# A change to a kernel

A Trainium2 kernel in Tile for eight cores. Each change is traced through the code before it is run; then its result is given, and at the end why.

## The inputs

From the reference program:

~~~python
D_MODEL = 1024
BATCH = 1
SEQ = 512
DEPTH = 1
DA_HEADS = 8
DA_DK = 64
DA_DV = 2 * DA_DK
Q_BLOCK = 128
ML_HEADS = 4
ML_DK = 128
ML_DV = 256
ML_CHUNK = 128
CONV_K = 4
PEER_HEADS = 8
PEER_TOPK = 16
N_KEYS = 128
N_EXPERTS = N_KEYS * N_KEYS
PEER_DKEY = 128
PEER_CHUNK = 128
DA_QK_W = DA_HEADS * 2 * DA_DK
DA_V_W = DA_HEADS * DA_DV
ML_QK_W = ML_HEADS * ML_DK
ML_V_W = ML_HEADS * ML_DV
IN_SIZES = (DA_QK_W, DA_QK_W, DA_V_W, ML_QK_W, ML_QK_W, ML_V_W, ML_V_W,
            ML_HEADS, ML_HEADS, D_MODEL, D_MODEL)
IN_W = sum(IN_SIZES)
ALPHA = (2 * DEPTH) ** 0.25
BETA = (8 * DEPTH) ** -0.25
LN_EPS = 1e-5
kernel_name = "hybrid_diffattn_mlstm_peer_deepnorm_adaln"
~~~

The reference program's inputs, by name, type and shape, before any split over the cores:

~~~text
x: bfloat16 [1, 512, 1024]
c: bfloat16 [1, 1024]
w_ada: bfloat16 [1, 1024, 6144]
b_ada: bfloat16 [1, 6144]
w_in: bfloat16 [1, 1024, 8200]
b_if: bfloat16 [1, 2, 4]
conv_w: bfloat16 [1, 4, 1024]
conv_b: bfloat16 [1, 1024]
da_lambda: bfloat16 [1, 4, 64]
da_subln_g: bfloat16 [1, 128]
ml_norm_g: bfloat16 [1, 1024]
w_br_attn: bfloat16 [1, 1024, 1024]
w_br_mlstm: bfloat16 [1, 1024, 1024]
w_out: bfloat16 [1, 1024, 1024]
ln1_g: bfloat16 [1, 1024]
ln1_b: bfloat16 [1, 1024]
peer_wq: bfloat16 [1, 1024, 1024]
peer_keys: bfloat16 [1, 2, 128, 64]
peer_u: bfloat16 [1, 16384, 1024]
peer_v: bfloat16 [1, 16384, 1024]
ln2_g: bfloat16 [1, 1024]
ln2_b: bfloat16 [1, 1024]
~~~

## The kernel

This version passes the check below. Parts that the changes do not touch are left out, as marked.

~~~python
import math
import numpy as np
import ml_dtypes
import concourse.bass as bass
from concourse import mybir
F32 = mybir.dt.float32
BF = mybir.dt.bfloat16
U32 = mybir.dt.uint32
A = mybir.ActivationFunctionType
O = mybir.AluOpType
X = mybir.AxisListType.X
DBG = None
WARM = 10
WARM2 = 9
U0 = 0
T = 512
D = 1024
G8 = [list(range(8))]
AX = ("core_a", "core_b", "hbm")
ALPHA = 2.0 ** 0.25
EPS = 1e-5
NEG = -1.0e30
OFF = dict(daq=0, dak=1024, dav=2048, mlq=3072, mlk=3584, mlv=4096, mlo=5120,
           mli=6144, mlf=6148, ga=6152, gm=7176)
def input_shard_spec():
    return {
        "peer_u": (None, AX, None),
        "peer_v": (None, AX, None),
    }
# ... lines 30 to 43 left out
CAND = [(0, 16), (1, 8), (2, 5), (3, 4), (4, 3), (5, 2), (6, 2), (7, 2)] + [(j, 1) for j in range(8, 16)]
def kernel(tc, ins, outs):
    nc = tc.nc
    V, S, P, PE = nc.vector, nc.scalar, nc.gpsimd, nc.tensor
    out = outs[0]
    def dump(name, ap):
        if DBG is None:
            return
        t = nc.dram_tensor("dbg_" + name, list(ap.shape), ap.dtype)
        nc.sync.dma_start(t[tuple(slice(None) for _ in ap.shape)], ap)
        DBG["dbg_" + name] = 1
# ... lines 55 to 61 left out
    ORD = mybir.DependencyInfo(mybir.DependencyClass.NoSync, mybir.DependencyReason.SCHED_ONLY)
    mm_i = [0]
    SYNC = mybir.DependencyInfo(mybir.DependencyClass.Sync, mybir.DependencyReason.DATA)
    bulk = []
    def load(dst, src, lag=4):
        d = nc.sync.dma_start(out=dst, in_=src)
        if len(bulk) >= lag:
            tc.add_manual_dep(d.ins, bulk[-lag].ins.name, SYNC, reason="bound the queue")
        bulk.append(d)
    def small(dst, src):
        nc.sync.dma_start(out=dst, in_=src)
    def evac(dst, src):
        mm_i[0] += 1
        if mm_i[0] % 2:
            S.copy(dst, src)
        else:
            V.tensor_copy(dst, src)
    cur = {}
    def open_cc(dsts):
        cur["ctx"] = tc.collective(replica_groups=G8, shared_outs=dsts, sems=len(dsts))
        cur["cc"] = cur["ctx"].__enter__()
        cur["sems"] = list(cur["cc"].sems)
    def close_cc():
        cur["ctx"].__exit__(None, None, None)
    def gather(dst, src, pat="R p f -> S p R f"):
        cc, recv = cur["cc"], cur["sems"].pop(0)
        inc = cc.remote_dma_broadcast_einops(dst, src, remote_sem=recv, repeat=pat)
        cc.wait_inc(recv, inc, acquire=[dst])
    def a2a(dst, src, pat="R P S F -> S P R F"):
        cc, recv = cur["cc"], cur["sems"].pop(0)
        inc = cc.remote_dma_broadcast_einops(dst, src, remote_sem=recv, rearrange=pat)
        cc.wait_inc(recv, inc, acquire=[dst])
    with (
        tc.sbuf_pool(name="keep", bufs=1) as kp,
# ... lines 96 to 99 left out
        tc.tile_pool(name="drm", bufs=1, space=bass.MemoryType.DRAM) as drm,
    ):
        def mm_t(bf=False):
            return psm.tile([128, 1024], BF, name="mm") if bf else psm.tile([128, 512], F32, name="mm")
        def tr_t():
            return pst.tile([128, 1024], BF, name="tr")
        def sm_t():
            return pss.tile([128, 512], F32, name="sm")
        cb = kp.tile([128, 384], BF, name="cb")
        cf = kp.tile([128, 512], F32, name="cf")
        cint = kp.tile([128, 178], U32, name="cint")
        cvec = kp.tile([128, 8], BF, name="cvec")
        onesb = kp.tile([1, 512], BF, name="onesb")
        negb = kp.tile([1, 128], BF, name="negb")
        onesf = kp.tile([128, 128], F32, name="onesf")
        mhalf = kp.tile([128, 8], F32, name="mhalf")
# ... lines 116 to 119 left out
        ones2 = kp.tile([2, 1], BF, name="ones2")
# ... lines 121 to 123 left out
        eps2 = kp.tile([1, 2], F32, name="eps2")
        V.memset(eps2[:, 0:1], 0.0)
        V.memset(eps2[:, 1:2], EPS)
        ident, maskN, maskT = (cb[:, i * 128:(i + 1) * 128] for i in range(3))
        identf, triu, pairf, quadf = (cf[:, i * 128:(i + 1) * 128] for i in range(4))
        iota7 = cint[:, 0:128]
        code50 = cint[:, 128:178]
        xres = kp.tile([128, 512], BF, name="xres")
        lnr = kp.tile([128, 2, 512], BF, name="lnr")
        lnq = kp.tile([128, 2, 256], BF, name="lnq")
        kn = kp.tile([128, 2, 64], BF, name="kn")
        uT = kp.tile([128, 4, 8, 512], BF, name="uT")
        def u_load(g, lag=2):
            d = nc.sync.dma_start_transpose(out=uT[:, g], in_=ins["peer_u"][0, g * 512:(g + 1) * 512, :])
            tc.add_manual_dep(d.ins, bulk[-lag].ins.name, SYNC, reason="bound the queue")
            bulk.append(d)
        def warm(n):
            wps = mm_t()
            for _ in range(n):
                PE.matmul(wps[:, 0:384], lhsT=ident, rhs=cb[:, 0:384], start=True, stop=True)
        def rsqrt(dst, src):
            P.tensor_tensor(dst, src, mhalf[0:src.shape[0], 0:src.shape[1]], op=O.pow)
        with tc.sbuf_pool(name="ph1", bufs=1) as p1, tc.sbuf_pool(name="ph1b", bufs=2) as p1b:
            wada_src = ins["w_ada"][0].rearrange("(p k) n -> p k n", p=128)
            xs = p1.tile([128, 4, D], BF, name="xs")
            def load_x(tb):
                nc.sync.dma_start(out=xs[:, tb], in_=ins["x"][0, tb * 128:(tb + 1) * 128, :])
            load_x(0)
            load_x(1)
            wada1 = p1.tile([128, 8, 256], BF, name="wada1")
            nc.sync.dma_start(out=wada1[:], in_=wada_src[:, :, bass.ds(pid * 256, 256)])
            bada = p1.tile([6, 128], BF, name="bada")
# ... lines 156 to 160 left out
            wn_ = p1.tile([128, 2, D], BF, name="wn")
            wnb = p1.tile([128, 8, 2], BF, name="wnb")
            wn = wn_[:].rearrange("p a d -> p (a d)").rearrange("p (k c) -> p k c", k=8)
            wt = {}
            def load_w(nm, idx):
                wt[nm] = p1.tile([128, 8, 128], BF, name="w_" + nm)
                load(wt[nm][:], win[:, :, bass.ds(idx * 128 + OFF[nm], 128)], 3)
# ... lines 168 to 173 left out
            cwr = p1.tile([4, 256], BF, name="cwr")
            small(cwr[:, 0:128], ins["conv_w"][0, :, bass.ds(head * 128, 128)])
            small(cwr[:, 128:256], ins["conv_w"][0, :, bass.ds(head * 128 + 512, 128)])
            cbr = p1.tile([1, 256], BF, name="cbr")
            small(cbr[:, 0:128], ins["conv_b"][:, bass.ds(head * 128, 128)])
            small(cbr[:, 128:256], ins["conv_b"][:, bass.ds(head * 128 + 512, 128)])
            bif = p1.tile([128, 2], BF, name="bif")
# ... lines 181 to 186 left out
            lamt = p1.tile([128, 256], BF, name="lamt")
            small(lamt[:], ins["da_lambda"][0].rearrange("a b -> (a b)").partition_broadcast(128))
            grow = p1.tile([2, 128], BF, name="grow")
# ... lines 190 to 192 left out
            cf32 = p1.tile([128, 8], F32, name="cf32")
            th = p1.tile([128, 8], F32, name="cth")
# ... lines 195 to 198 left out
            shl = p1.tile([128, 8, 2], BF, name="shl")
            V.tensor_copy(shl[:, :, 0], th[:])
            V.tensor_sub(shl[:, :, 1], th[:], shl[:, :, 0])
            mods = {nm: kp.tile([128, 8, nj], F32, name=nm) for nm, nj in [("mod1", 2), ("mod2", 4)]}
            yaall = kp.tile([128, 8, 64], BF, name="yaall")
            ymall = kp.tile([128, 8, 128], BF, name="ymall")
            gall = kp.tile([128, 8, 2, 64], BF, name="gall")
            gall_f = gall[:].rearrange("p r a t -> p r (a t)")
            open_cc([mods["mod1"][:]])
            def ada(w, nj, j0, nm):
# ... lines 209 to 214 left out
                modc = p1.tile([128, nj], F32, name=nm + "c")
# ... lines 216 to 224 left out
            sc1p = kp.tile([128, 8], F32, name="sc1p")
            V.tensor_scalar_add(sc1p[:], mod1[:, 8:16], 1.0)
            xh = xs
            acc3 = p1.tile([128, 2], F32, name="acc3")
            sq3 = p1b.tile([128, D], BF, name="p0")
            ag4 = p1.tile([128, 4, 2], F32, name="ag4")
            rs4 = p1.tile([128, 4], F32, name="rs4")
            for tb in range(3):
                st = p1b.tile([128, 2, 6], F32, name="st")
# ... lines 234 to 248 left out
            hT = p1.tile([128, 8, T], BF, name="hT")
# ... lines 250 to 266 left out
            wada2 = p1.tile([128, 8, 512], BF, name="xs")
            for hh in range(2):
                load(wada2[:, hh * 4:(hh + 1) * 4], wada_src[:, hh * 4:(hh + 1) * 4, bass.ds(pid * 512 + 2048, 512)])
            wg = p1.tile([128, 8, 256], BF, name="wg")
# ... lines 271 to 286 left out
            def load_d(nm, every=0):
                wD[nm] = w16p.tile([128, 8, D], BF, name="w16")
                src = ins[nm][0].rearrange("(k p) n -> p k n", p=128)
                for hh in range(8):
                    load(wD[nm][:, hh:hh + 1], src[:, hh:hh + 1])
                    if every and smalls:
                        small(*smalls.pop(0))
            load_d("w_br_attn")
            load_d("w_br_mlstm")
            load_d("w_out", 1)
            def zT(nm):
                ps = mm_t()
                for k in range(8):
                    PE.matmul(ps[:], lhsT=wt[nm][:, k, :], rhs=hT[:, k, :], start=(k == 0), stop=(k == 7))
                return ps
            z_sched = tc.manual_schedule(engines={mybir.EngineType.PE, mybir.EngineType.Pool})
            z_sched.__enter__()
            gif = p1.tile([128, 4, 2], F32, name="gif")
            gps = sm_t()
            mlq_ps = mm_t()
            for k in range(8):
                for tb in range(4):
# ... lines 309 to 311 left out
            biff = p1.tile([128, 2], F32, name="biff")
            V.tensor_copy(biff[:], bif[:])
            V.tensor_tensor(gif[:], gif[:], biff[:].unsqueeze(1).to_broadcast([128, 4, 2]), op=O.add)
            gi, gf = gif[:, :, 0], gif[:, :, 1]
            ab = p1.tile([128, 4], F32, name="ab")
# ... lines 317 to 319 left out
            lf = p1.tile([128, 4], F32, name="lf")
            V.scalar_tensor_tensor(lf[:], gf, 0.0, ab[:], op0=O.min, op1=O.subtract)
            ex = p1.tile([128, 4], F32, name="ex")
# ... lines 323 to 325 left out
            for nm in ["mlq", "mlk"]:
                ps = mlq_ps if nm == "mlq" else zT(nm)
                pre = pre_[nm] = p1.tile([128, 515], BF, name="pre_" + nm)
                V.memset(pre[:, 0:3], 0.0)
                S.copy(pre[:, 3:515], ps[:])
            cw_ps = mm_t()
            for i in range(2):
                PE.matmul(cw_ps[:, i * 5:i * 5 + 4], lhsT=cwr[:, i * 128:(i + 1) * 128], rhs=ident[0:4, 0:4], start=True, stop=True)
                PE.matmul(cw_ps[:, i * 5 + 4:i * 5 + 5], lhsT=cbr[:, i * 128:(i + 1) * 128], rhs=ident[0:1, 0:1], start=True, stop=True)
            cwc = p1.tile([128, 10], F32, name="cwc")
            V.tensor_copy(cwc[:], cw_ps[:, 0:10])
            def conv(nm, ci):
                pre = pre_[nm]
                cv = p1.tile([128, 512], F32, name="cv") if ci else p1b.tile([128, 512], F32, name="p0")
                c = lambda j: cwc[:, ci * 5 + j:ci * 5 + j + 1]
                if ci == 0:
                    V.tensor_scalar(cv[:], pre[:, 0:512], c(0), c(4), op0=O.mult, op1=O.add)
                    for j in range(1, 4):
                        V.scalar_tensor_tensor(cv[:], pre[:, j:j + 512], c(j), cv[:], op0=O.mult, op1=O.add)
                else:
                    P.tensor_scalar(cv[:], pre[:, 0:512], c(0), c(4), op0=O.mult, op1=O.add)
                    for j in range(1, 4):
                        cj = p1.tile([128, 512], F32, name="cj")
                        P.tensor_scalar_mul(cj[:], pre[:, j:j + 512], c(j))
                        P.tensor_tensor(cv[:], cv[:], cj[:], op=O.add)
                return cv
            def silu(nm, cv):
                tq = p1b.tile([128, 512], F32, name="p1")
                S.activation(tq[:], cv[:], A.Tanh, scale=0.5)
                qkT[nm] = p1.tile([128, 512], BF, name="T_" + nm)
                V.scalar_tensor_tensor(qkT[nm][:], tq[:], 1.0, cv[:], op0=O.add, op1=O.mult)
            cvk = conv("mlk", 1)
            cvq = conv("mlq", 0)
            qT = p1.tile([128, 512], BF, name="qT")
            kT = p1.tile([128, 512], BF, name="kT")
            ps = zT("daq")
            S.mul(qT[:], ps[:], 0.125)
            ps = zT("dak")
            S.copy(kT[:], ps[:])
            cum = sm_t()
            PE.matmul(cum[:, 0:4], lhsT=triu, rhs=lf[:], start=True, stop=False)
            PE.matmul(cum[:, 0:4], lhsT=onesf[:], rhs=ex[:], start=False, stop=True)
            cc_ = p1.tile([128, 4], F32, name="cc_")
            V.tensor_sub(cc_[:], gi, cum[:, 0:4])
            bsb = p1.tile([128, 4], F32, name="bsb")
            V.tensor_sub(bsb[:], gi, cc_[:])
            yaT = p1.tile([128, 8, 64], BF, name="yaT")
            ymT = p1.tile([128, 8, 128], BF, name="ymT")
            P.memset(ymT[:, :, 64:128], 0.0)
            ssq = p1.tile([128, 8], F32, name="ssq")
            s0s = p1.tile([128, 4], F32, name="s0s")
            def scores(qb):
                n = 128 * (qb + 1)
                pr, sm1 = [], None
                for m in range(2):
                    sc = mm_t()
                    PE.matmul(sc[:, 0:n], lhsT=qT[m * 64:(m + 1) * 64, qb * 128:(qb + 1) * 128], rhs=kT[m * 64:(m + 1) * 64, 0:n], start=True, stop=False)
                    PE.matmul(sc[:, n - 128:n], lhsT=ident, rhs=maskN, start=False, stop=True)
                    mx = p1b.tile([128, 1], F32, name=f"mx{m}")
                    V.tensor_reduce(mx[:], sc[:, 0:n], axis=X, op=O.max, negate=True)
                    p = p1b.tile([128, 512], F32, name=f"p{m}")
                    if m == 0:
                        acc = s0s[:, qb:qb + 1]
                    else:
                        sm1 = p1b.tile([128, 1], F32, name="sm1")
                        acc = sm1[:]
                    S.activation(p[:, 0:n], sc[:, 0:n], A.Exp, bias=mx[:], accum_out=acc)
                    pr.append(p)
                return pr, sm1
            a_ins = {}
            def attend_a(qb, pr, sm1):
                n = 128 * (qb + 1)
                V.reciprocal(sm1[:], sm1[:])
                V.tensor_scalar(sm1[:], sm1[:], s0s[:, qb:qb + 1], nlam[:], op0=O.mult, op1=O.mult)
                a = p1b.tile([128, 512], BF, name="a")
                a_ins[qb] = V.scalar_tensor_tensor(a[:, 0:n], pr[1][:, 0:n], sm1[:], pr[0][:, 0:n], op0=O.mult, op1=O.add)
                return a
            def attend_t(qb, a):
                n = 128 * (qb + 1)
                tp = tr_t()
                for kb in range(qb + 1):
                    PE.transpose(tp[:, kb * 128:(kb + 1) * 128], a[:, kb * 128:(kb + 1) * 128], ident)
                aT = p1.tile([128, n], BF, name=f"aT{qb}")
                S.copy(aT[:, 0:n], tp[:, 0:n])
                return aT
            def attend_v(qb, aT):
                for kb in range(qb + 1):
                    PE.matmul(oda[:, qb * 128:(qb + 1) * 128], lhsT=aT[:, kb * 128:(kb + 1) * 128], rhs=vda[:, kb, :], start=(kb == 0), stop=(kb == qb))
            def attend_sq(qb):
                junk = p1b.tile([128, 128], BF, name="junk")
                S.activation(junk[:, 0:128], oda[:, qb * 128:(qb + 1) * 128], A.Square, accum_out=ssq[:, qb:qb + 1])
            vml = p1.tile([128, 4, 129], BF, name="vml")
            vda = p1.tile([128, 4, 128], BF, name="vda")
            V.memset(vml[:, :, 128:129], 1.0)
            def values(tb):
                ps = mm_t()
                for k in range(8):
                    PE.matmul(ps[:, 0:256], lhsT=hT[:, k, tb * 128:(tb + 1) * 128], rhs=wn[:, k, :], start=(k == 0), stop=(k == 7))
                S.copy(vml[:, tb, 0:128], ps[:, 0:128])
                S.copy(vda[:, tb, :], ps[:, 128:256])
            chl = p1.tile([128, 2, 4], BF, name="chl")
            V.tensor_copy(chl[:, 0], cc_[:])
            V.tensor_sub(chl[:, 1], cc_[:], chl[:, 0])
            crow = sm_t()
            for tb in range(4):
                for hl in range(2):
                    PE.matmul(crow[0:1, tb * 128:(tb + 1) * 128], lhsT=chl[:, hl, tb:tb + 1], rhs=ident, start=(hl == 0), stop=(hl == 1))
            lp = p1.tile([128, 2], F32, name="lp")
            ljunk = p1.tile([128, 2, 64], F32, name="ljunk")
# ... lines 435 to 437 left out
            nlam = p1.tile([128, 1], F32, name="nlam")
            lpe = p1.tile([128, 2], F32, name="lpe")
# ... lines 440 to 442 left out
            crs = p1b.tile([128, 512], F32, name="p0")[0:1]
            S.copy(crs[:], crow[0:1, :])
            Mr = p1.tile([1, 512], F32, name="Mr")
            V.tensor_tensor_scan(Mr[:], crs[:], crs[:], 0.0, op0=O.max, op1=O.max)
            Mhl = p1.tile([1, 2, 512], BF, name="Mhl")
# ... lines 448 to 456 left out
            to = p1.tile([128, 512], BF, name="to")
            sgo = p1.tile([128, 512], BF, name="sgo")
# ... lines 459 to 463 left out
            for tb in range(4):
                for hl in range(2):
                    PE.matmul(emp[:, tb:tb + 1], lhsT=Mhl[:, hl, tb * 128:(tb + 1) * 128], rhs=onesb[0:1, 0:1], start=(hl == 0), stop=(hl == 1))
            emt = p1.tile([128, 4], F32, name="emt")
            V.tensor_add(emt[:], bsb[:], emp[:, 0:4])
            S.activation(emt[:], emt[:], A.Exp, scale=-1.0)
            bps = mm_t()
            for hl in range(2):
                PE.matmul(bps[:], lhsT=negb[:], rhs=Mhl[:, hl, :], start=(hl == 0), stop=(hl == 1))
            PT = p1.tile([128, 4, 512], BF, name="PT")
            Es = []
            for j in range(4):
                n = 512 - 128 * j
                E = p1.tile([128, n], F32, name=f"E{j}")
                S.activation(E[:], bps[:, j * 128:512], A.Exp, bias=cc_[:, j:j + 1])
                P.affine_select(out=E[:, 0:128], in_=E[:, 0:128], pattern=[[1, 128]], compare_op=O.is_ge, fill=0.0, base=0, channel_multiplier=-1)
                Es.append(E)
            def pt_block(j):
                n = 512 - 128 * j
                sp = mm_t()
                PE.matmul(sp[:, 0:n], lhsT=qkT["mlk"][:, j * 128:(j + 1) * 128], rhs=qkT["mlq"][:, j * 128:512], start=True, stop=True)
                pti = V.scalar_tensor_tensor(PT[:, j, j * 128:512], sp[:, 0:n], 0.25 * 128 ** -0.5, Es[j][:], op0=O.mult, op1=O.mult)
                if j == 1:
                    tc.add_manual_dep(pti.ins, a_ins[3].ins.name, ORD, reason="vector order")
            values(2)
            gates = p1.tile([128, 8, 2, 64], BF, name="gates")
            def gate_z(i):
                ps = mm_t()
                for k in range(8):
                    PE.matmul(ps[:], lhsT=wg[:, k, i * 128:(i + 1) * 128], rhs=hT[:, k, :], start=(k == 0), stop=(k == 7))
                S.activation(gates[:, :, i, :], ps[:].rearrange("p (s t) -> p s t", s=8), A.Tanh, scale=0.5)
# ... lines 495 to 501 left out
            gml = p1.tile([128, 2], F32, name="gml")
            gmp = emp
            PE.matmul(gmp[:, 8:10], lhsT=grow[:], rhs=ident[0:2, 0:2], start=True, stop=True)
            V.tensor_scalar_mul(gml[:, 0:1], gmp[:, 8:9], 0.5)
            V.tensor_scalar_mul(gml[:, 1:2], gmp[:, 9:10], 0.8)
# ... lines 507 to 513 left out
            nq = p1.tile([128, 4], F32, name="nq")
            def num(tb):
                nu = mm_t()
                for j in range(tb + 1):
                    PE.matmul(nu[:, 0:129], lhsT=PT[:, j, tb * 128:(tb + 1) * 128], rhs=vml[:, j, :], start=(j == 0), stop=(j == tb))
                nums.append(nu)
                junk = p1b.tile([128, 128], BF, name="junk")
                S.activation(junk[:, 0:128], nu[:, 0:128], A.Square, accum_out=ssq[:, 4 + tb:5 + tb])
                V.tensor_copy(nq[:, tb:tb + 1], nu[:, 128:129])
                yb = p1.tile([128, 128], BF, name=f"yb{tb}")
                V.tensor_copy(yb[:], nu[:, 0:128])
                ybs.append(yb)
            def den():
                V.scalar_tensor_tensor(nq[:], nq[:], -1.0, nq[:], op0=O.mult, op1=O.max)
                V.tensor_max(nq[:], nq[:], emt[:])
                V.scalar_tensor_tensor(nq[:], nq[:], 0.5 * EPS, nq[:], op0=O.mult, op1=O.mult)
                V.scalar_tensor_tensor(nq[:], ssq[:, 4:8], 1.0 / 256, nq[:], op0=O.mult, op1=O.add)
                V.tensor_copy(dhl[:, 0], nq[:])
                V.tensor_sub(dhl[:, 1], nq[:], dhl[:, 0])
            dhl = p1.tile([128, 2, 4], BF, name="dhl")
# ... lines 534 to 540 left out
                attend_v(qb, aT[qb])
            for qb in range(4):
                attend_sq(qb)
            sa = p1.tile([128, 4], F32, name="sa")
            V.scalar_tensor_tensor(s0s[:], s0s[:], EPS, s0s[:], op0=O.mult, op1=O.mult)
            V.scalar_tensor_tensor(sa[:], ssq[:, 0:4], 1.0 / 128, s0s[:], op0=O.mult, op1=O.add)
            rsqrt(sa[:], sa[:])
            for tb in range(4):
                PE.transpose(tpm[:, tb * 128:(tb + 1) * 128], ybs[tb][:], ident)
            V.tensor_mul(ymT[:, :, 0:64], tpm[:, 0:512].rearrange("p (s t) -> p s t", s=8), sgo[:].rearrange("p (s t) -> p s t", s=8))
            dn = mm_t()
            for tb in range(4):
                PE.matmul(dn[0:2, tb * 128:(tb + 1) * 128], lhsT=dhl[:, :, tb], rhs=ident, start=True, stop=True)
            S.copy(ymT[0:2, :, 64:128], dn[0:2, :].rearrange("p (s t) -> p s t", s=8))
            a2a(ymall[:], ymT[:])
            m2hl = p1.tile([128, 2, 32], BF, name="m2hl")
            V.tensor_copy(m2hl[:, 0], mod2)
            V.tensor_sub(m2hl[:, 1], mod2, m2hl[:, 0])
            rows = kp.tile([128, 3, 512], F32, name="rows")
            gt2q = kp.tile([128, 256], F32, name="gt2q")
            def mod_row(q):
                rp = mm_t()
                for dh in range(2):
                    for j in range(4):
                        for hl in range(2):
                            c = q * 8 + dh * 4 + j
                            PE.matmul(rp[dh * 64:(dh + 1) * 64, j * 128:(j + 1) * 128], lhsT=m2hl[:, hl, c:c + 1].to_broadcast([128, 64]), rhs=ident,
                                      start=(hl == 0), stop=(hl == 1))
                S.activation(rows[:, q, :], rp[:], A.Identity, scale=(0.5 if q == 0 else 1.0), bias=(1.0 if q == 2 else 0.0))
            tp = tr_t()
            for qb in range(4):
                yb = p1.tile([128, 128], BF, name=f"ya{qb}")
                V.tensor_scalar_mul(yb[:], oda[:, qb * 128:(qb + 1) * 128], sa[:, qb:qb + 1])
                PE.transpose(tp[:, qb * 128:(qb + 1) * 128], yb[:], ident)
            V.tensor_scalar_mul(yaT[:].rearrange("p s t -> p (s t)"), tp[:, 0:512], gml[:, 1:2])
            a2a(yaall[:], yaT[:])
            mod_row(0)
            close_cc()
            ymv = ymall[:].rearrange("p (a b) c -> p a b c", b=2)
            rp = sm_t()
            for r in range(8):
                PE.matmul(rp[0:64, r // 2:r // 2 + 1], lhsT=ymall[0:2, r, 64:128], rhs=ones2[:], start=(r % 2 == 0), stop=(r % 2 == 1))
            rn = kp.tile([64, 4], F32, name="rn")
            V.tensor_copy(rn[:], rp[0:64, 0:4])
            rsqrt(rn[:], rn[:])
            rhl = kp.tile([64, 2, 4], BF, name="rhl")
            V.tensor_copy(rhl[:, 0], rn[:])
            V.tensor_sub(rhl[:, 1], rn[:], rhl[:, 0])
            load_d("peer_wq", 1)
            u_load(3, 4)
            mod_row(1)
            mod_row(2)
            rp = mm_t()
            for dq in range(4):
                for j in range(2):
                    for hl in range(2):
                        c = 24 + dq * 2 + j
                        PE.matmul(rp[dq * 32:(dq + 1) * 32, j * 128:(j + 1) * 128], lhsT=m2hl[:, hl, c:c + 1].to_broadcast([128, 32]), rhs=ident,
                                  start=(hl == 0), stop=(hl == 1), tile_position=(0, dq * 32))
            S.copy(gt2q[:], rp[:, 0:256])
            rb = mm_t()
            for h in range(4):
                for hl in range(2):
                    PE.matmul(rb[:, h * 64:(h + 1) * 64], lhsT=rhl[:, hl, h:h + 1].to_broadcast([64, 128]), rhs=ident[0:64, 0:64], start=(hl == 0), stop=(hl == 1))
            ymn = kp.tile([128, 8, 64], BF, name="ymn")
            V.tensor_tensor(ymn[:].rearrange("p (a b) t -> p a b t", b=2), ymv[:, :, :, 0:64],
                            rb[:, 0:256].rearrange("p (a t) -> p a t", a=4).unsqueeze(2).to_broadcast([128, 4, 2, 64]), op=O.mult)
        with tc.sbuf_pool(name="ph2b", bufs=4, reuse_waits="tile") as p2b, tc.sbuf_pool(name="ph2", bufs=1, reuse_waits="tile") as p2:
            def proj(w, act):
                ps = mm_t()
                for j in range(8):
                    for r in range(8):
                        PE.matmul(ps[:, j * 64:(j + 1) * 64], lhsT=w[:, r, j * 128:(j + 1) * 128], rhs=act[:, r, :], start=(r == 0), stop=(r == 7))
                return ps
            gate4 = gall[:].rearrange("p (a g) b t -> p a g b t", g=2)
            pa = proj(wD["w_br_attn"], yaall)
            ya_ = p2.tile([128, 8, 64], F32, name="ya_")
            V.scalar_tensor_tensor(ya_[:].rearrange("p (a b) t -> p a b t", b=2), gate4[:, :, 0], 1.0, pa[:].rearrange("p (a b t) -> p a b t", a=4, b=2), op0=O.add, op1=O.mult)
            ym_ = p2.tile([128, 8, 64], F32, name="ym_")
            yT = p2.tile([128, 8, 64], BF, name="yT")
            for jh in range(2):
                js = slice(jh * 4, jh * 4 + 4)
                pm = mm_t()
                for j in range(4):
                    for r in range(8):
                        PE.matmul(pm[:, j * 64:(j + 1) * 64], lhsT=wD["w_br_mlstm"][:, r, (jh * 4 + j) * 128:(jh * 4 + j + 1) * 128], rhs=ymn[:, r, :], start=(r == 0), stop=(r == 7))
                ymi = V.scalar_tensor_tensor(ym_[:, js].rearrange("p (a b) t -> p a b t", b=2), gate4[:, jh * 2:jh * 2 + 2, 1], 1.0, pm[:, 0:256].rearrange("p (a b t) -> p a b t", a=2, b=2), op0=O.add, op1=O.mult)
                if jh:
                    tc.add_manual_dep(ymi.ins, yti.ins.name, SYNC, reason="order")
                yti = V.tensor_add(yT[:, js], ya_[:, js], ym_[:, js])
            po = mm_t()
            for kh in range(2):
                for dh in range(2):
                    for k in range(kh * 4, kh * 4 + 4):
                        PE.matmul(po[dh * 64:(dh + 1) * 64, :], lhsT=yT[:, k, :], rhs=wD["w_out"][:, k, dh * 512:(dh + 1) * 512], start=(k == 0), stop=(k == 7))
            scr = p2.tile([128, 512], F32, name="scr")
            def lnorm(dst, src, nm, g, b, fill=0, avg=pairf, st=None):
                if st is None:
                    st = p2.tile([128, 6], F32, name=nm + "st")
                    V.bn_stats(st[:], src)
                ag = p2.tile([128, 2], F32, name=nm + "ag")
                V.bn_aggr(ag[:], st[:])
                V.scalar_tensor_tensor(ag[:, 1:2], ag[:, 0:1], ag[:, 0:1], ag[:, 1:2], op0=O.mult, op1=O.add)
                pp = sm_t()
                warm(fill)
                PE.matmul(pp[:, 0:2], lhsT=onesf[0:1, :], rhs=eps2[:], start=True, stop=False)
                PE.matmul(pp[:, 0:2], lhsT=avg, rhs=ag[:], start=False, stop=True)
                mu = p2.tile([128, 2], F32, name=nm + "mu")
                V.tensor_copy(mu[:], pp[:, 0:2])
                var = p2.tile([128, 1], F32, name=nm + "var")
                V.scalar_tensor_tensor(var[:], mu[:, 0:1], mu[:, 0:1], mu[:, 1:2], op0=O.mult, op1=O.subtract, reverse1=True)
                rsqrt(var[:], var[:])
                sc = scr[:, 0:src.shape[1]]
                V.scalar_tensor_tensor(sc, src, mu[:, 0:1], g, op0=O.subtract, op1=O.mult)
                V.scalar_tensor_tensor(dst, sc, var[:], b, op0=O.mult, op1=O.add)
            keysT = p2.tile([128, 128], BF, name="keysT")
            tp = tr_t()
            PE.transpose(tp[:, 0:128], kn[:].rearrange("n a d -> n (a d)"), ident)
            V.tensor_copy(keysT[:], tp[:, 0:128])
            u1 = p2.tile([128, 512], F32, name="u1")
            V.tensor_mul(u1[:], po[:], rows[:, 0, :])
            V.scalar_tensor_tensor(u1[:], xres[:], ALPHA, u1[:], op0=O.mult, op1=O.add)
            x1 = p2.tile([128, 512], F32, name="x1")
            lnorm(x1[:], u1[:], "l1", lnr[:, 0, :], lnr[:, 1, :], 10)
            x1q = p2.tile([128, 2, 256], F32, name="x1q")
            for h in range(2):
                for dq in range(4):
                    small(x1q[dq * 32:(dq + 1) * 32, h, :], x1[(dq // 2) * 64 + h * 32:(dq // 2) * 64 + h * 32 + 32, (dq % 2) * 256:(dq % 2 + 1) * 256])
            h2 = p2.tile([128, 512], BF, name="h2")
            lnorm(h2[:], x1[:], "l2", rows[:, 2, :], rows[:, 1, :], 12)
            warm(WARM2)
            tp = tr_t()
            for j in range(4):
                PE.transpose(tp[:, j * 128:(j + 1) * 128], h2[:, j * 128:(j + 1) * 128], ident)
            h2T = p2.tile([128, 4, 2, 64], BF, name="h2T")
            h2t = p2.tile([128, 2, 8, 256], BF, name="h2all")
            h2all = [h2t[:, i] for i in range(2)]
            gsend = [w16p.tile([128, 8, 16, 64], BF, name="w16")[:].rearrange("p s e t -> p (s e t)").rearrange("p (h s e t) -> p h s e t", h=2, s=8, e=16)][0]
            grecv = [w16p.tile([128, 8, 16, 64], BF, name="w16")[:].rearrange("p s e t -> p (s e t)").rearrange("p (h s e t) -> p h s e t", h=2, s=8, e=16)][0]
            open_cc([h2all[0], h2all[1]] + [grecv[:, h].rearrange("p r e t -> p r (e t)") for h in range(2)])
            for i in range(2):
                (V.tensor_copy, S.copy)[i](h2T[:, 2 * i:2 * i + 2].rearrange("p j d t -> p (j d t)"), tp[:, i * 256:(i + 1) * 256])
                gather(h2all[i], h2T[:, 2 * i:2 * i + 2].rearrange("p j d t -> p (j d t)"))
            h2v = [h2all[i].rearrange("p r (j d t) -> p r j d t", j=2, d=2) for i in range(2)]
            dump("x1", x1[:])
            dump("h2", h2[:])
            pq = mm_t()
            for h in range(8):
                for kk in range(8):
                    dh, j = kk // 4, kk % 4
                    PE.matmul(pq[:, h * 64:(h + 1) * 64], lhsT=wD["peer_wq"][:, kk, h * 128:(h + 1) * 128], rhs=h2T[:, j, dh, :], start=(kk == 0), stop=(kk == 7))
            irep = p2.tile([128, 128, 16], BF, name="irep")
            P.iota(irep[:], pattern=[[1, 128], [0, 16]], base=0, channel_multiplier=0, allow_small_or_imprecise_dtypes=True)
            j16 = p2b.tile([128, 16, 128], BF, name="t4k")
            P.iota(j16[:], pattern=[[1, 16], [0, 128]], base=0, channel_multiplier=0, allow_small_or_imprecise_dtypes=True)
            qpT = p2.tile([128, 8, 64], BF, name="qpT")
            S.copy(qpT[:].rearrange("p h t -> p (h t)"), pq[:])
            actT = w16p.tile([128, 16, 512], BF, name="w16")
            act_first, act_ps = [], {}
            def act_block(e, k0=0, k1=8):
                if k0 == 0:
                    act_ps[e] = mm_t()
                ps = act_ps[e]
                for kk in range(k0, k1):
                    j, dh = kk // 2, kk % 2
                    mm_ins = PE.matmul(ps[:], lhsT=uT[:, e // 4, dh * 4 + j, (e % 4) * 128:(e % 4 + 1) * 128], rhs=h2v[j // 2][:, :, j % 2, dh, :], start=(kk == 0), stop=(kk == 7))
                    if not act_first:
                        act_first.append(mm_ins.ins.name)
                if k1 == 8:
                    S.activation(actT[:, e, :], ps[:], A.Gelu)
            act_block(0, 0, 4)
            ss = p2.tile([128, 2, 4, 128], U32, name="ss")
            sv = p2.tile([128, 2, 4, 16], F32, name="sv")
            for p in range(2):
                sp = mm_t()
                for g in range(4):
                    PE.matmul(sp[:, g * 128:(g + 1) * 128], lhsT=qpT[p * 64:(p + 1) * 64, 2 * g:2 * g + 2, :].rearrange("p h t -> p (h t)"), rhs=keysT[p * 64:(p + 1) * 64, :], start=True, stop=True)
                V.scalar_tensor_tensor(ss[:, p], sp[:].bitcast(U32).rearrange("p (g n) -> p g n", g=4), 0xFFFFFF80, iota7.unsqueeze(1).to_broadcast([128, 4, 128]),
                                       op0=O.bitwise_and, op1=O.bitwise_or)
            act_block(0, 4, 8)
# ... lines 721 to 729 left out
            siu = p2.tile([128, 2, 4, 16], U32, name="siu")
            V.tensor_scalar(siu[:], sv[:].bitcast(U32), 127, None, op0=O.bitwise_and)
            sirep = p2b.tile([128, 16, 8, 16], BF, name="t4k")
            S.copy(sirep[:], siu[:].rearrange("p a g j -> p j (a g)").unsqueeze(3).to_broadcast([128, 16, 8, 16]))
            cand = p2.tile([128, 4, 50], F32, name="cand")
            c0 = 0
            for j1, n in [(0, 16), (1, 8), (2, 5), (3, 4), (4, 3)]:
                V.tensor_tensor(cand[:, :, c0:c0 + n], sv[:, 1, :, 0:n], sv[:, 0, :, j1:j1 + 1].to_broadcast([128, 4, n]), op=O.add)
                c0 += n
            V.tensor_tensor(cand[:, :, 36:42].rearrange("p g (a b) -> p g a b", a=3), sv[:, 1, :, 0:2].unsqueeze(2).to_broadcast([128, 4, 3, 2]),
                            sv[:, 0, :, 5:8].unsqueeze(3).to_broadcast([128, 4, 3, 2]), op=O.add)
            V.tensor_tensor(cand[:, :, 42:50], sv[:, 0, :, 8:16], sv[:, 1, :, 0:1].to_broadcast([128, 4, 8]), op=O.add)
            candu = cand[:].bitcast(U32)
            V.scalar_tensor_tensor(candu, candu, 0xFFFFFF00, code50.unsqueeze(1).to_broadcast([128, 4, 50]), op0=O.bitwise_and, op1=O.bitwise_or)
            cv = p2.tile([128, 4, 16], F32, name="cv")
            for g in range(4):
# ... lines 746 to 749 left out
            ef = p2.tile([128, 4, 16], F32, name="ef")
            V.tensor_tensor(ef[:], cv[:], cv[:, :, 0:1].to_broadcast([128, 4, 16]), op=O.subtract)
            S.activation(ef[:], ef[:], A.Exp)
            jj = p2.tile([128, 2, 4, 16], U32, name="jj")
            V.tensor_scalar(jj[:, 0], cv[:].bitcast(U32), 255, 4, op0=O.bitwise_and, op1=O.logical_shift_right)
            V.tensor_scalar(jj[:, 1], cv[:].bitcast(U32), 15, None, op0=O.bitwise_and)
            jf = p2.tile([128, 128], BF, name="jf")
            V.tensor_copy(jf[:], jj[:].rearrange("p i g k -> p (i g k)"))
            eq = p2b.tile([128, 16, 128], BF, name="t4k")
            V.tensor_tensor(eq[:], j16[:], jf[:].unsqueeze(1).to_broadcast([128, 16, 128]), op=O.is_equal)
            V.tensor_tensor(eq[:], eq[:], sirep[:].rearrange("p j a k -> p j (a k)"), op=O.mult)
            for n in (8, 4, 2):
                V.tensor_tensor(eq[:, 0:n], eq[:, 0:n], eq[:, n:2 * n], op=O.add)
            vals = p2.tile([128, 192], BF, name="vals")
            V.tensor_tensor(vals[:, 0:128], eq[:, 0], eq[:, 1], op=O.add)
            es = p2.tile([128, 4], F32, name="es")
            V.reduce_sum(es[:], ef[:], axis=X)
            V.reciprocal(es[:], es[:])
            V.tensor_tensor(vals[:, 128:192].rearrange("p (g k) -> p g k", g=4), ef[:], es[:].unsqueeze(2).to_broadcast([128, 4, 16]), op=O.mult)
            dump("vals", vals[:])
            vsel = p2.tile([128, 3, 64], BF, name="vsel")
            def sel():
                for hh in range(2):
                    vps = sm_t()
                    for q in range(3):
                        PE.matmul(vps[hh * 64:(hh + 1) * 64, q * 64:(q + 1) * 64],
                                  lhsT=vals[hh * 64:(hh + 1) * 64, q * 64:(q + 1) * 64],
                                  rhs=ident[hh * 64:(hh + 1) * 64, hh * 64:(hh + 1) * 64], start=True, stop=True)
                    V.tensor_copy(vsel[hh * 64:(hh + 1) * 64].rearrange("p q t -> p (q t)"), vps[hh * 64:(hh + 1) * 64, 0:192])
            def g_chunk(q):
                oa = p2b.tile([128, 128, 16], BF, name="t4k")
                ob = p2b.tile([128, 128, 16], BF, name="t4k")
                tsl = slice(q * 16, (q + 1) * 16)
                V.tensor_tensor(ob[:], irep[:], vsel[:, 1, tsl].unsqueeze(1).to_broadcast([128, 128, 16]), op=O.is_equal)
                V.tensor_tensor(ob[:], ob[:], vsel[:, 2, tsl].unsqueeze(1).to_broadcast([128, 128, 16]), op=O.mult)
                V.tensor_tensor(oa[:], irep[:], vsel[:, 0, tsl].unsqueeze(1).to_broadcast([128, 128, 16]), op=O.is_equal)
                for t4 in range(4):
                    gp = mm_t()
                    for tt in range(4):
                        t = t4 * 4 + tt
                        PE.matmul(gp[:, tt * 128:(tt + 1) * 128], lhsT=ob[:, :, t], rhs=oa[:, :, t], start=True, stop=True)
                    h, tq0 = q // 2, (q % 2) * 16 + t4 * 4
                    dst = gsend[:, h].rearrange("p s e t -> p (s e) t")[:, :, tq0:tq0 + 4]
                    S.copy(dst, gp[:].rearrange("p (t i) -> p i t", t=4))
                if q % 2 == 1:
                    h = q // 2
                    a2a(grecv[:, h].rearrange("p r e t -> p r (e t)"), gsend[:, h].rearrange("p s e t -> p s (e t)"))
            if True:
# ... lines 798 to 804 left out
                for e in range(12, 16):
                    act_block(e)
            z_sched.__exit__(None, None, None)
            close_cc()
            vt = p2.tile([128, 16, D], BF, name="vt")
            vsrc = ins["peer_v"][0].rearrange("(e p) d -> p e d", p=128)
            for q in range(16):
                d = nc.sync.dma_start(out=vt[:, q:q + 1], in_=vsrc[:, q:q + 1])
                tc.add_manual_dep(d.ins, (act_first[0] if q < 4 else bulk[-4].ins.name), SYNC, reason="after the exchange")
                bulk.append(d)
            wTt = w16p.tile([128, 2, 16, 256], BF, name="w16")
# ... lines 816 to 821 left out
            yfb = w16p.tile([128, 2, 2, 2048], BF, name="w16")
# ... lines 823 to 831 left out
            oall = p2.tile([128, 2, 8, 256], BF, name="h2all")
            f3 = lambda ap: ap.rearrange("p r a t -> p r (a t)")
            open_cc([f3(yfr[0][0]), f3(yfr[0][1]), f3(yfr[1][0]), oall[:, 0], f3(yfr[1][1]), f3(yfr[1][2]), oall[:, 1]])
            def chunk(ps, h, dc, es):
                for e in es:
                    PE.matmul(ps[:, 0:256], lhsT=vt[:, e, dc * 128:(dc + 1) * 128], rhs=wTt[:, h, e, :], start=(e == 0), stop=(e == 15))
            def put(ps, h, i, a):
                evac(yfT[h][i][:, :, a, :], ps[:, 0:256].rearrange("p (s t) -> p s t", s=8))
            def send(h, i):
                a2a(f3(yfr[h][i]), f3(yfT[h][i]))
            def piece(h, i, mid=None):
                for a, dc in enumerate(pieces[h][i]):
                    if a == 1 and mid:
                        mid()
                    ps = mm_t()
                    chunk(ps, h, dc, range(16))
                    put(ps, h, i, a)
                send(h, i)
            o1 = p2.tile([128, 2, 256], F32, name="o1")
            ost = p2.tile([128, 2, 2, 6], F32, name="ost")
            ob_ = p2.tile([128, 2, 256], BF, name="ob_")
            def reduce_piece(h, i, yp):
                for a, dc in enumerate(pieces[h][i]):
                    dq, j = dc // 2, dc % 2
                    for r in range(8):
                        red = PE.matmul(yp[dq * 32:(dq + 1) * 32, 0:128], lhsT=yfr[h][i][:, r, a, :], rhs=ident, start=(r == 0), stop=(r == 7), tile_position=(0, dq * 32))
                return red
            def residual(h, j, yp):
                cs = slice(j * 128, (j + 1) * 128)
                V.tensor_mul(o1[:, h, cs], yp[:, 0:128], gt2q[:, cs])
                V.scalar_tensor_tensor(o1[:, h, cs], x1q[:, h, cs], ALPHA, o1[:, h, cs], op0=O.mult, op1=O.add)
                V.bn_stats(ost[:, h, j, :], o1[:, h, cs])
            late = []
            def finish(h):
                lnorm(ob_[:, h], o1[:, h], f"l3{h}", lnq[:, 0, :], lnq[:, 1, :], avg=quadf, st=ost[:, h].rearrange("p a b -> p (a b)"))
                gather(oall[:, h], ob_[:, h])
                for dq in range(4):
                    eng = nc.sync if dq % 2 == 0 else nc.scalar
                    d = eng.dma_start(out=out[0].rearrange("(r h t) d -> h t r d", r=8, h=2)[h][:, :, dq * 256:(dq + 1) * 256], in_=oall[dq * 32:(dq + 1) * 32, h])
                    if h == 0:
                        late.append(d)
            f_sched = tc.manual_schedule(engines={mybir.EngineType.PE})
            f_sched.__enter__()
            ps4 = [mm_t() for _ in range(4)]
            for a in range(4):
                chunk(ps4[a], 0, pieces[0][0][a], range(12))
# ... lines 878 to 888 left out
            residual(0, 1, yp)
            piece(1, 1, lambda: finish(0))
            yp = sm_t()
            reduce_piece(1, 0, yp)
# ... lines 893 to 897 left out
            for d in late:
                tc.add_manual_dep(d.ins, red.ins.name, SYNC, reason="after the last exchange")
            residual(1, 1, yp)
            finish(1)
            close_cc()
            f_sched.__exit__(None, None, None)
~~~

## The check

Each version is built for the chip and then run in the instruction-level simulator with its race detector on. The run must end, and the outputs must be finite and agree with the reference within bounds. A version can fail by a data race, a semaphore race, a deadlock, NaN or inf, wrong values, a read of memory that it has not written, or a refusal by the build. The simulator fills memory that was never written with NaN and refuses most reads of bytes that still belong to an earlier tile. Tile gives a tile its slot at its first write; tiles of one tag take their slots in the order in which the code first writes them, while other ready work may be reordered; a deadlock over slots is found when the kernel is built.

## Change 1, to the kernel above

~~~diff
--- before.py
+++ after.py
@@ -589,31 +589,20 @@
             load_d("peer_wq", 1)
             u_load(3, 4)
             mod_row(1)
-            mod_row(2)
-            rp = mm_t()
-            for dq in range(4):
-                for j in range(2):
-                    for hl in range(2):
-                        c = 24 + dq * 2 + j
-                        PE.matmul(rp[dq * 32:(dq + 1) * 32, j * 128:(j + 1) * 128], lhsT=m2hl[:, hl, c:c + 1].to_broadcast([128, 32]), rhs=ident,
-                                  start=(hl == 0), stop=(hl == 1), tile_position=(0, dq * 32))
-            S.copy(gt2q[:], rp[:, 0:256])
-            rb = mm_t()
-            for h in range(4):
-                for hl in range(2):
-                    PE.matmul(rb[:, h * 64:(h + 1) * 64], lhsT=rhl[:, hl, h:h + 1].to_broadcast([64, 128]), rhs=ident[0:64, 0:64], start=(hl == 0), stop=(hl == 1))
-            ymn = kp.tile([128, 8, 64], BF, name="ymn")
-            V.tensor_tensor(ymn[:].rearrange("p (a b) t -> p a b t", b=2), ymv[:, :, :, 0:64],
-                            rb[:, 0:256].rearrange("p (a t) -> p a t", a=4).unsqueeze(2).to_broadcast([128, 4, 2, 64]), op=O.mult)
         with tc.sbuf_pool(name="ph2b", bufs=4, reuse_waits="tile") as p2b, tc.sbuf_pool(name="ph2", bufs=1, reuse_waits="tile") as p2:
-            def proj(w, act):
-                ps = mm_t()
-                for j in range(8):
-                    for r in range(8):
-                        PE.matmul(ps[:, j * 64:(j + 1) * 64], lhsT=w[:, r, j * 128:(j + 1) * 128], rhs=act[:, r, :], start=(r == 0), stop=(r == 7))
-                return ps
             gate4 = gall[:].rearrange("p (a g) b t -> p a g b t", g=2)
-            pa = proj(wD["w_br_attn"], yaall)
+            pa = mm_t()
+            for j in range(8):
+                for r in range(8):
+                    PE.matmul(pa[:, j * 64:(j + 1) * 64], lhsT=wD["w_br_attn"][:, r, j * 128:(j + 1) * 128], rhs=yaall[:, r, :], start=(r == 0), stop=(r == 7))
+                if j == 3:
+                    rb = mm_t()
+                    for h in range(4):
+                        for hl in range(2):
+                            PE.matmul(rb[:, h * 64:(h + 1) * 64], lhsT=rhl[:, hl, h:h + 1].to_broadcast([64, 128]), rhs=ident[0:64, 0:64], start=(hl == 0), stop=(hl == 1))
+                    ymn = kp.tile([128, 8, 64], BF, name="ymn")
+                    V.tensor_tensor(ymn[:].rearrange("p (a b) t -> p a b t", b=2), ymv[:, :, :, 0:64],
+                                    rb[:, 0:256].rearrange("p (a t) -> p a t", a=4).unsqueeze(2).to_broadcast([128, 4, 2, 64]), op=O.mult)
             ya_ = p2.tile([128, 8, 64], F32, name="ya_")
             V.scalar_tensor_tensor(ya_[:].rearrange("p (a b) t -> p a b t", b=2), gate4[:, :, 0], 1.0, pa[:].rearrange("p (a b t) -> p a b t", a=4, b=2), op0=O.add, op1=O.mult)
             ym_ = p2.tile([128, 8, 64], F32, name="ym_")
@@ -634,7 +623,7 @@
                     for k in range(kh * 4, kh * 4 + 4):
                         PE.matmul(po[dh * 64:(dh + 1) * 64, :], lhsT=yT[:, k, :], rhs=wD["w_out"][:, k, dh * 512:(dh + 1) * 512], start=(k == 0), stop=(k == 7))
             scr = p2.tile([128, 512], F32, name="scr")
-            def lnorm(dst, src, nm, g, b, fill=0, avg=pairf, st=None):
+            def lnorm(dst, src, nm, g, b, fill=lambda: None, avg=pairf, st=None):
                 if st is None:
                     st = p2.tile([128, 6], F32, name=nm + "st")
                     V.bn_stats(st[:], src)
@@ -642,7 +631,7 @@
                 V.bn_aggr(ag[:], st[:])
                 V.scalar_tensor_tensor(ag[:, 1:2], ag[:, 0:1], ag[:, 0:1], ag[:, 1:2], op0=O.mult, op1=O.add)
                 pp = sm_t()
-                warm(fill)
+                fill()
                 PE.matmul(pp[:, 0:2], lhsT=onesf[0:1, :], rhs=eps2[:], start=True, stop=False)
                 PE.matmul(pp[:, 0:2], lhsT=avg, rhs=ag[:], start=False, stop=True)
                 mu = p2.tile([128, 2], F32, name=nm + "mu")
@@ -657,17 +646,26 @@
             tp = tr_t()
             PE.transpose(tp[:, 0:128], kn[:].rearrange("n a d -> n (a d)"), ident)
             V.tensor_copy(keysT[:], tp[:, 0:128])
+            def mod_gt2():
+                rp = mm_t()
+                for dq in range(4):
+                    for j in range(2):
+                        for hl in range(2):
+                            c = 24 + dq * 2 + j
+                            PE.matmul(rp[dq * 32:(dq + 1) * 32, j * 128:(j + 1) * 128], lhsT=m2hl[:, hl, c:c + 1].to_broadcast([128, 32]), rhs=ident,
+                                      start=(hl == 0), stop=(hl == 1), tile_position=(0, dq * 32))
+                S.copy(gt2q[:], rp[:, 0:256])
             u1 = p2.tile([128, 512], F32, name="u1")
             V.tensor_mul(u1[:], po[:], rows[:, 0, :])
             V.scalar_tensor_tensor(u1[:], xres[:], ALPHA, u1[:], op0=O.mult, op1=O.add)
             x1 = p2.tile([128, 512], F32, name="x1")
-            lnorm(x1[:], u1[:], "l1", lnr[:, 0, :], lnr[:, 1, :], 10)
+            lnorm(x1[:], u1[:], "l1", lnr[:, 0, :], lnr[:, 1, :], lambda: (mod_row(2), mod_gt2()))
             x1q = p2.tile([128, 2, 256], F32, name="x1q")
             for h in range(2):
                 for dq in range(4):
                     small(x1q[dq * 32:(dq + 1) * 32, h, :], x1[(dq // 2) * 64 + h * 32:(dq // 2) * 64 + h * 32 + 32, (dq % 2) * 256:(dq % 2 + 1) * 256])
             h2 = p2.tile([128, 512], BF, name="h2")
-            lnorm(h2[:], x1[:], "l2", rows[:, 2, :], rows[:, 1, :], 12)
+            lnorm(h2[:], x1[:], "l2", rows[:, 2, :], rows[:, 1, :], lambda: warm(12))
             warm(WARM2)
             tp = tr_t()
             for j in range(4):
~~~

### Trace

**Step 1. Hunks.**
- Hunk 1a: inside the `ph1` block, `mod_row(2)`, the `gt2q` matmuls, the `rb` matmuls and `ymn` are removed. They touch `m2hl`, `rhl`, `ymv`, `rows`, `gt2q` and tag `mm`.
- Hunk 1b: `proj` is dissolved into a loop filling `pa`. After `j == 3` it opens `rb`, runs 8 matmuls, allocates `ymn` from `kp` and writes it on the vector engine. This is inside `ph2`.
- Hunk 2: the `fill` default changes from `0` to `lambda: None`.
- Hunk 3: `warm(fill)` becomes `fill()`.
- Hunk 4: a new `mod_gt2` repeats the removed `gt2q` block. The `l1` norm passes `lambda: (mod_row(2), mod_gt2())`, and the `l2` norm passes `lambda: warm(12)`. These run inside `ph2`.

**Step 2. The `pa` loop and `rb`.** `pa` is `[128, 512]` F32, or 2048 bytes, one bank. Trip j=0 writes columns 0:64 with r=0 start and r=7 stop. Trip j=3 writes 192:256, and its group closes at r=7 before `rb` begins. Trip j=7 writes 448:512. `rb` is a second `mm` tile. Could its `start=True` clear bits under `pa`? The Trainium skill's PSUM page limits the clear to the 2 KiB bank holding the output, and two live tiles never share one. No `pa` group is open at that point either. The later `ps4 = [mm_t() for _ in range(4)]` holds four `mm` tiles at once, so two live ones fit. Closed.

**Step 3. `rb` operands.** `rhl` is `kp.tile([64, 2, 4], BF)`, written by `V.tensor_copy(rhl[:, 0], rn[:])` and `V.tensor_sub(rhl[:, 1], ...)` before the moved code. For h=0, hl=0 the lhsT is `[64, 128]` broadcast, rhs is `ident[0:64, 0:64]`, and the output is columns 0:64. For h=3 it is 192:256. The reader takes `rb[:, 0:256]`, all written. `ymv` views `ymall`, a `kp` tile received before `close_cc()`. These sources are in `keep`, which stays open.

**Step 4. `ymn`.** It is written whole, 8×64 per partition, before `pm` reads `ymn[:, r, :]`. The `tensor_tensor` has one PSUM input (`rb`), which is legal on the vector engine. It is a `kp` allocation made while an inner pool is open. `rows` and `rn` are likewise taken from `kp` while `ph1` is open, so late allocation from `kp` is an exercised path, and the byte count does not grow. Closed.

**Step 5. `fill`.** The calls are `l1` with a lambda, `l2` with `lambda: warm(12)`, and `l3{h}` with the default returning None. No integer reaches `fill()`. `proj` had one caller, now inlined. Closed.

**Step 6. `mod_row(2)` and `mod_gt2` in the new place: outputs.** `mod_row(2)` writes `rows[:, 2, :]` through the scalar engine. The first reader is the `l2` norm's `g` operand, later in the code. `gt2q` is first read in `residual`. Both outputs are `kp` tiles. The new `rp` tiles come from `mm` while `po` may still be live. `po` is read by `V.tensor_mul(u1[:], po[:], ...)`, which does not depend on the fill. No slot cycle appears there.

The fill's groups close before the two `pp` matmuls and use other banks. The `dh` and `dq` groups in `rp` write partitions 0:64 and 64:128, or 32-partition quadrants, so a clear in one does not reach another. Closed.

**Step 7. `mod_row(2)` and `mod_gt2`: inputs.** Both read `lhsT=m2hl[:, hl, c:c + 1]`. For `mod_row(2)`, c = 16 + dh·4 + j runs from 16 to 23. For `mod_gt2`, c = 24 + dq·2 + j runs from 24 to 31. All are inside the 32 columns.

Who owns those bytes at this time? The tile is made by `m2hl = p1.tile([128, 2, 32], BF, name="m2hl")`, and no hunk touches that line. `p1` is `tc.sbuf_pool(name="ph1", bufs=1) as p1`, whose `with` body now ends after `mod_row(1)`. The next line opens `ph2b` and `ph2` with `reuse_waits="tile"`, so they reuse the space that `ph1` gave up. Previously the last readers of `m2hl` stood inside the body. Now 32 matmuls of `mod_row(2)`... corrected count: 2·4·2 = 16, plus 16 of `mod_gt2`, 32 in total, read it after the pool has ended.

**Step 8. Does anything keep `m2hl` alive?** Is there a copy into `kp`? The names `rows`, `gt2q`, `rn` and `rhl` are in `kp`, and `mod2` lives in `mods`, but `m2hl` itself is only in `p1`. Before the `l1` fill, `ph2` has already first-written `ya_`, `ym_`, `yT`, `l1st`, `l1ag`, `keysT` and `u1`. Which of them, if any, lies over `m2hl` (128 bytes per partition) depends on the layout, and parts of `ph1` are left out. The bytes could instead fall under a later tile such as the 32 KiB `vt`, in which case the values might still be intact at the read.

The lifetime fault does not depend on that layout: the read names a tile whose pool is closed and whose bytes are handed on.

**Step 9. Could it appear as a deadlock instead?** If an early `ph2` tile waits for every reader of `m2hl`, and that tile feeds `po`, the matmul order (PE is under `z_sched`) puts the fill after `po`, and a cycle forms. That needs both the overlap and a release that counts accessors traced after the pool closed. The printed lines settle neither. A build-time refusal of a released tile is also conceivable.

**Step 10. Neighbours and removed waits.** The removed `warm(10)` touched only a scratch bank. The removed `ph1` block carried no semaphore. `u_load(3, 4)` and `load_d("peer_wq", 1)` stay in place, and `close_cc()` still precedes the moved readers of `yaall` and `ymall`.

**Step 11. Forecast.** The `pa`/`rb` interleave, `ymn` and the `fill` rewrite all close. One fault stands: `m2hl` belongs to `ph1` but is read by `mod_row(2)` and `mod_gt2` inside `ph2`, after its bytes were released for other tiles. The most direct form is a read of memory that no longer belongs to that tile. A slot cycle or a refusal are the weaker alternatives, and survival through a lucky layout is the remaining chance.

Verdict before the run: it reads memory that it has not written, or goes out of bounds (chance of passing: 14 in 100).

### Result

The version deadlocked.

~~~text
concourse.bass_interp.DeadlockException: Deadlock detected!
Core 0, ins I-959, BassTilePoolBoundary (release boundary of pool ph1) from kernel.py::146 deadlocked waiting for instruction I-1175, InstMatmult from kernel.py::655 to complete in instruction I-959
Core 0, ins I-959, BassTilePoolBoundary (release boundary of pool ph1) from kernel.py::146 deadlocked waiting for instruction I-1150, InstMatmult from kernel.py::567 to complete in instruction I-959
Core 0, ins I-959, BassTilePoolBoundary (release boundary of pool ph1) from kernel.py::146 deadlocked waiting for instruction I-1177, InstMatmult from kernel.py::655 to complete in instruction I-959
Core 0, ins I-959, BassTilePoolBoundary (release boundary of pool ph1) from kernel.py::146 deadlocked waiting for instruction I-1152, InstMatmult from kernel.py::567 to complete in instruction I-959
Core 0, ins I-959, BassTilePoolBoundary (release boundary of pool ph1) from concourse/kerne
~~~

## Trying a fix

Steps 7 to 9: the `ph1` release boundary, I-959, waits for matmuls at lines 567 (`mod_row`) and 655 (`mod_gt2`), readers of `m2hl` that the `l1` fill puts behind `ph2` work. The message is cut. `m2hl` must outlive `ph1`, so `kp` must hold it.

~~~diff
--- before.py
+++ after.py
@@ -554,5 +554,5 @@
             S.copy(ymT[0:2, :, 64:128], dn[0:2, :].rearrange("p (s t) -> p s t", s=8))
             a2a(ymall[:], ymT[:])
-            m2hl = p1.tile([128, 2, 32], BF, name="m2hl")
+            m2hl = kp.tile([128, 2, 32], BF, name="m2hl")
             V.tensor_copy(m2hl[:, 0], mod2)
             V.tensor_sub(m2hl[:, 1], mod2, m2hl[:, 0])
~~~

With `m2hl` in `kp`, the boundary of `ph1` no longer waits for the 32 late matmuls, and their other operands already live in `keep`. The new cost is 128 bytes per partition beside the `ph2` tiles; the left-out lines hide the exact total, so an overflow is possible. The remaining `mm` tiles are released by readers that do not need the fill. A second hidden fault looks unlikely. Chance of passing: 86 in 100.

The patched version passed the check.

The run confirms that `m2hl` in `kp` removes the deadlock and that the space suffices in the simulated check; the patched version was not run on a chip. The patch cures the fault and keeps the whole change, for 128 bytes per partition held beyond `ph1`. "`kp` must hold it" is too strong: a second tile in `p2`, filled from `mod2` (likely a view into `mods`), could serve the late readers. No hunk was tested alone.

## Why change 1 failed

A pool's release boundary depends on every accessor of its tiles, those traced after its `with` body included. The failed run shows it: the boundary has a lower instruction number than the matmuls for which it waits. Before the change, all printed readers of `m2hl` stood inside the body of `ph1`, so no late reader held the boundary. The return edge, from the late matmuls through earlier `ph2` work to the boundary, is inferred.

On a chip. The build stops while the instructions are being ordered, so no program exists and nothing reaches a chip.

The trace in hindsight. Step 7 found the cause. The forecast went wrong in steps 8, 9 and 11. Step 8 called the bytes "handed on" and step 11 called them "released", both assuming that the release happens where the `with` ends.

Step 9 built a cycle of the reported kind, then set it aside because it "needs both the overlap and a release that counts accessors traced after the pool closed". The second condition is how Tile's release is defined. The first is not shown to be needed: the wait named is the release boundary of the whole pool, and the message does not say whether a tile lies over `m2hl`. The printed `z_sched`, and `po` standing before the fill, gave the order. Step 11 thus ranked a stale read, which the release rule excludes, above the deadlock to which that rule points.

The count of 32 late matmuls in step 7 is right. The patched version keeps the hunks that steps 2 to 6 traced and passes, which agrees with their closings.

To carry over. When a change moves reads or writes past the end of a pool's `with` body, check which pool owns each operand. In Tile a late accessor holds back the pool's release, so if that accessor stands behind work needing the freed space, forecast a deadlock rather than a stale access.
